# Reordering the SSM output hi/lo splits and the last attention transpose's PSUM copy in the step schedule

A Trainium2 kernel in raw Bass, reviewed for correctness before it was run.

## The reference

~~~python
import math
import jax, jax.numpy as jnp
from jax import lax
import numpy as np
D_MODEL = 1024
BATCH = 1
SEQ = 512
DEPTH = 2
CHUNK = 64
EPS = 1e-6
HEAD_DIM = 64
A_HEADS = 8
A_KV_HEADS = 2
A_WINDOW = 128
A_WIN_CHUNKS = A_WINDOW // CHUNK
A_WIDTH = A_HEADS * HEAD_DIM
N_BUCKETS = 32
MAX_DISTANCE = 128
R_HEADS = 4
R_QK_DIM = 64
R_V_DIM = 128
R_WIDTH = R_HEADS * R_V_DIM
S_HEADS = 8
S_HEAD_DIM = 64
S_D_INNER = S_HEADS * S_HEAD_DIM
S_STATE = 64
S_GROUPS = 2
S_CONV = 4
S_XBC = S_D_INNER + 2 * S_GROUPS * S_STATE
D_MIX = A_WIDTH + R_WIDTH + S_D_INNER
IN_SPLITS = (A_HEADS * HEAD_DIM, A_KV_HEADS * HEAD_DIM, A_KV_HEADS * HEAD_DIM,
             R_HEADS * R_QK_DIM, R_HEADS * R_QK_DIM, R_WIDTH, R_WIDTH,
             S_D_INNER, S_XBC, S_HEADS)
D_IN = sum(IN_SPLITS)
FFN_DIM = 2816
FFN_CONV = 3
kernel_name = 'hybrid_swa_retention_ssd_convffn'
def rms_norm(x, g):
    xf = x.astype(jnp.float32)
    y = xf * lax.rsqrt(jnp.mean(xf * xf, axis=-1, keepdims=True) + EPS)
    return (y * g.astype(jnp.float32)).astype(x.dtype)
def causal_dwconv(x, w, b):
    K = w.shape[0]
    S = x.shape[1]
    xp = jnp.pad(x, ((0, 0), (K - 1, 0), (0, 0)))
    y = b
    for k in range(K):
        y = y + w[k] * xp[:, k:k + S]
    return y
def t5_bucket(rel):
    nb = N_BUCKETS // 2
    n = -rel
    ret = jnp.where(n < 0, nb, 0)
    n = jnp.abs(n)
    max_exact = nb // 2
    nf = jnp.maximum(n, 1).astype(jnp.float32)
    large = max_exact + (jnp.log(nf / max_exact) / math.log(MAX_DISTANCE / max_exact)
                         * (nb - max_exact)).astype(jnp.int32)
    large = jnp.minimum(large, nb - 1)
    return ret + jnp.where(n < max_exact, n, large)
def rotary(x, pos):
    half = x.shape[-1] // 2
    inv = 10000.0 ** (-jnp.arange(half, dtype=jnp.float32) / half)
    ang = pos.astype(jnp.float32)[:, None] * inv[None, :]
    cos = jnp.cos(ang)[None, :, None, :]
    sin = jnp.sin(ang)[None, :, None, :]
    xf = x.astype(jnp.float32)
    x1, x2 = xf[..., :half], xf[..., half:]
    return jnp.concatenate([x1 * cos - x2 * sin, x1 * sin + x2 * cos], axis=-1).astype(x.dtype)
def band_keys(t, nc):
    tp = jnp.pad(t, ((0, 0), (A_WIN_CHUNKS - 1, 0), (0, 0), (0, 0), (0, 0)))
    return jnp.concatenate([tp[:, i:i + nc] for i in range(A_WIN_CHUNKS)], axis=2)
def swa_sink_attention(q, k, v, sinks, attn_bias):
    Bn, S, _ = q.shape
    nc = S // CHUNK
    G = A_HEADS // A_KV_HEADS
    qc = q.reshape(Bn, nc, CHUNK, A_KV_HEADS, G, HEAD_DIM)
    kb = band_keys(k.reshape(Bn, nc, CHUNK, A_KV_HEADS, HEAD_DIM), nc)
    vb = band_keys(v.reshape(Bn, nc, CHUNK, A_KV_HEADS, HEAD_DIM), nc)
    logits = jnp.einsum('bcqhgd,bckhd->bchgqk', qc, kb).astype(jnp.float32) * (HEAD_DIM ** -0.5)
    logits = logits + attn_bias.reshape(A_KV_HEADS, G, CHUNK, A_WIN_CHUNKS * CHUNK)[None, None]
    kchunk = jnp.arange(A_WIN_CHUNKS * CHUNK) // CHUNK
    valid = (jnp.arange(nc)[:, None] + kchunk[None, :] - (A_WIN_CHUNKS - 1)) >= 0
    logits = jnp.where(valid[None, :, None, None, None, :], logits, -1e30)
    sink = jnp.broadcast_to(sinks.astype(jnp.float32).reshape(A_KV_HEADS, G)[None, None, :, :, None, None],
                            logits.shape[:-1] + (1,))
    p = jax.nn.softmax(jnp.concatenate([logits, sink], axis=-1), axis=-1)[..., :-1]
    out = jnp.einsum('bchgqk,bckhd->bcqhgd', p.astype(v.dtype), vb)
    return out.reshape(Bn, S, A_WIDTH)
def retention(q, k, v, g, gn_g):
    Bn, S, _ = q.shape
    nc = S // CHUNK
    pos = jnp.arange(S)
    q = rotary(q.reshape(Bn, S, R_HEADS, R_QK_DIM), pos)
    k = rotary(k.reshape(Bn, S, R_HEADS, R_QK_DIM), pos) * (R_QK_DIM ** -0.5)
    qc = q.reshape(Bn, nc, CHUNK, R_HEADS, R_QK_DIM)
    kc = k.reshape(Bn, nc, CHUNK, R_HEADS, R_QK_DIM)
    vc = v.reshape(Bn, nc, CHUNK, R_HEADS, R_V_DIM)
    log_gamma = jnp.log(1.0 - 2.0 ** (-5.0 - jnp.arange(R_HEADS, dtype=jnp.float32)))
    idx = jnp.arange(CHUNK, dtype=jnp.float32)
    diff = idx[:, None] - idx[None, :]
    decay_in = jnp.exp(log_gamma[:, None, None] * jnp.maximum(diff, 0.0)) * (diff >= 0)
    scores = jnp.einsum('bclhd,bcshd->bchls', qc, kc).astype(jnp.float32) * decay_in[None, None]
    y_in = jnp.einsum('bchls,bcshe->bclhe', scores, vc.astype(jnp.float32))
    k_decay = jnp.exp(log_gamma[:, None] * (CHUNK - 1 - idx)[None, :])
    kv = jnp.einsum('bcshd,bcshe->bchde', kc.astype(jnp.float32) * k_decay.T[None, None, :, :, None],
                    vc.astype(jnp.float32))
    chunk_decay = jnp.exp(log_gamma * CHUNK)[None, :, None, None]
    def step(R, kv_c):
        return chunk_decay * R + kv_c, R
    R0 = jnp.zeros((Bn, R_HEADS, R_QK_DIM, R_V_DIM), jnp.float32)
    _, R_prev = lax.scan(step, R0, jnp.moveaxis(kv, 1, 0))
    R_prev = jnp.moveaxis(R_prev, 0, 1)
    q_decay = jnp.exp(log_gamma[:, None] * (idx + 1.0)[None, :])
    y_cross = jnp.einsum('bclhd,bchde->bclhe', qc.astype(jnp.float32), R_prev) * q_decay.T[None, None, :, :, None]
    y = y_in + y_cross
    mu = jnp.mean(y, axis=-1, keepdims=True)
    var = jnp.mean(jnp.square(y - mu), axis=-1, keepdims=True)
    yn = ((y - mu) * lax.rsqrt(var + EPS)).reshape(Bn, S, R_WIDTH) * gn_g.astype(jnp.float32)
    return (jax.nn.silu(g.astype(jnp.float32)) * yn).astype(v.dtype)
def ssd_mixer(z, xbc, dt_raw, conv_w, conv_b, dt_bias, A_log, D_skip, norm_g):
    Bn, S, _ = z.shape
    nc = S // CHUNK
    HPG = S_HEADS // S_GROUPS
    xbc = jax.nn.silu(causal_dwconv(xbc, conv_w, conv_b))
    xs, Bm, Cm = jnp.split(xbc, [S_D_INNER, S_D_INNER + S_GROUPS * S_STATE], axis=-1)
    xs = xs.reshape(Bn, nc, CHUNK, S_GROUPS, HPG, S_HEAD_DIM).astype(jnp.float32)
    Bm = Bm.reshape(Bn, nc, CHUNK, S_GROUPS, S_STATE).astype(jnp.float32)
    Cm = Cm.reshape(Bn, nc, CHUNK, S_GROUPS, S_STATE).astype(jnp.float32)
    dt = jax.nn.softplus(dt_raw.astype(jnp.float32) + dt_bias.astype(jnp.float32))
    A = -jnp.exp(A_log.astype(jnp.float32))
    dt = dt.reshape(Bn, nc, CHUNK, S_GROUPS, HPG)
    a_cum = jnp.cumsum(dt * A.reshape(S_GROUPS, HPG), axis=2)
    xdt = xs * dt[..., None]
    causal = jnp.tril(jnp.ones((CHUNK, CHUNK), bool))[None, None, :, :, None, None]
    seg = a_cum[:, :, :, None] - a_cum[:, :, None, :]
    Lmat = jnp.exp(jnp.where(causal, seg, -jnp.inf))
    CB = jnp.einsum('bclgn,bcsgn->bclsg', Cm, Bm)
    y_diag = jnp.einsum('bclsgj,bcsgjp->bclgjp', CB[..., None] * Lmat, xdt)
    decay_states = jnp.exp(a_cum[:, :, -1:] - a_cum)
    states = jnp.einsum('bclgn,bclgjp->bcgjpn', Bm, xdt * decay_states[..., None])
    chunk_decay = jnp.exp(a_cum[:, :, -1])
    def step(hs, inp):
        st, dec = inp
        return dec[..., None, None] * hs + st, hs
    h0 = jnp.zeros((Bn, S_GROUPS, HPG, S_HEAD_DIM, S_STATE), jnp.float32)
    _, h_prev = lax.scan(step, h0, (jnp.moveaxis(states, 1, 0), jnp.moveaxis(chunk_decay, 1, 0)))
    h_prev = jnp.moveaxis(h_prev, 0, 1)
    y_off = jnp.einsum('bclgn,bcgjpn->bclgjp', Cm, h_prev) * jnp.exp(a_cum)[..., None]
    y = y_diag + y_off + D_skip.astype(jnp.float32).reshape(S_GROUPS, HPG)[:, :, None] * xs
    y = y.reshape(Bn, S, S_D_INNER)
    yg = (y * jax.nn.silu(z.astype(jnp.float32))).reshape(Bn, S, S_GROUPS, S_D_INNER // S_GROUPS)
    yg = yg * lax.rsqrt(jnp.mean(yg * yg, axis=-1, keepdims=True) + EPS)
    return (yg.reshape(Bn, S, S_D_INNER) * norm_g.astype(jnp.float32)).astype(z.dtype)
def conv_ffn(h, w_up, conv_w, conv_b, w_down):
    u = h @ w_up
    a, b = jnp.split(u, 2, axis=-1)
    a = causal_dwconv(a, conv_w, conv_b)
    return (jax.nn.silu(a) * b) @ w_down
def setup_inputs(seed: int = 0) -> dict:
    key = jax.random.key(seed)
    ks = jax.random.split(key, 20)
    f32 = jnp.float32
    def nrm(k, shape, s):
        return jax.random.normal(k, shape, f32) * s
    x = nrm(ks[0], (BATCH, SEQ, D_MODEL), 1.0)
    w_in = nrm(ks[1], (DEPTH, D_MODEL, D_IN), D_MODEL ** -0.5)
    w_out = nrm(ks[2], (DEPTH, D_MIX, D_MODEL), D_MIX ** -0.5)
    norm_mix_g = 1.0 + nrm(ks[3], (DEPTH, D_MODEL), 0.02)
    norm_ffn_g = 1.0 + nrm(ks[4], (DEPTH, D_MODEL), 0.02)
    final_norm_g = 1.0 + nrm(ks[5], (D_MODEL,), 0.02)
    rel_bias = nrm(ks[6], (N_BUCKETS, A_HEADS), 0.5)
    attn_sinks = nrm(ks[7], (DEPTH, A_HEADS), 0.5)
    ret_gn_g = 1.0 + nrm(ks[8], (DEPTH, R_WIDTH), 0.02)
    ssm_conv_w = nrm(ks[9], (DEPTH, S_CONV, S_XBC), S_CONV ** -0.5)
    ssm_conv_b = nrm(ks[10], (DEPTH, S_XBC), 0.01)
    dt0 = jnp.exp(jax.random.uniform(ks[11], (DEPTH, S_HEADS), f32, math.log(1e-3), math.log(1e-1)))
    ssm_dt_bias = dt0 + jnp.log(-jnp.expm1(-dt0))
    ssm_A_log = jnp.log(jax.random.uniform(ks[12], (DEPTH, S_HEADS), f32, 1.0, 16.0))
    ssm_D = 1.0 + nrm(ks[13], (DEPTH, S_HEADS), 0.1)
    ssm_norm_g = 1.0 + nrm(ks[14], (DEPTH, S_D_INNER), 0.02)
    ffn_w_up = nrm(ks[15], (DEPTH, D_MODEL, 2 * FFN_DIM), D_MODEL ** -0.5)
    ffn_conv_w = nrm(ks[16], (DEPTH, FFN_CONV, FFN_DIM), FFN_CONV ** -0.5)
    ffn_conv_b = nrm(ks[17], (DEPTH, FFN_DIM), 0.01)
    ffn_w_down = nrm(ks[18], (DEPTH, FFN_DIM, D_MODEL), FFN_DIM ** -0.5)
    return {'x': x, 'w_in': w_in, 'w_out': w_out, 'norm_mix_g': norm_mix_g,
            'norm_ffn_g': norm_ffn_g, 'final_norm_g': final_norm_g, 'rel_bias': rel_bias,
            'attn_sinks': attn_sinks, 'ret_gn_g': ret_gn_g, 'ssm_conv_w': ssm_conv_w,
            'ssm_conv_b': ssm_conv_b, 'ssm_dt_bias': ssm_dt_bias, 'ssm_A_log': ssm_A_log,
            'ssm_D': ssm_D, 'ssm_norm_g': ssm_norm_g, 'ffn_w_up': ffn_w_up,
            'ffn_conv_w': ffn_conv_w, 'ffn_conv_b': ffn_conv_b, 'ffn_w_down': ffn_w_down}
def reference(x, w_in, w_out, norm_mix_g, norm_ffn_g, final_norm_g, rel_bias, attn_sinks,
              ret_gn_g, ssm_conv_w, ssm_conv_b, ssm_dt_bias, ssm_A_log, ssm_D, ssm_norm_g,
              ffn_w_up, ffn_conv_w, ffn_conv_b, ffn_w_down):
    offs = [int(o) for o in np.cumsum(IN_SPLITS)[:-1]]
    qi = jnp.arange(CHUNK)
    kj = jnp.arange(A_WIN_CHUNKS * CHUNK)
    rel = kj[None, :] - (A_WIN_CHUNKS - 1) * CHUNK - qi[:, None]
    attn_bias = jnp.transpose(rel_bias[t5_bucket(rel)], (2, 0, 1)).astype(jnp.float32)
    for l in range(DEPTH):
        h = rms_norm(x, norm_mix_g[l])
        aq, ak, av, rq, rk, rv, rg, sz, sxbc, sdt = jnp.split(h @ w_in[l], offs, axis=-1)
        ya = swa_sink_attention(aq, ak, av, attn_sinks[l], attn_bias)
        yr = retention(rq, rk, rv, rg, ret_gn_g[l])
        ys = ssd_mixer(sz, sxbc, sdt, ssm_conv_w[l], ssm_conv_b[l], ssm_dt_bias[l],
                       ssm_A_log[l], ssm_D[l], ssm_norm_g[l])
        x = x + jnp.concatenate([ya, yr, ys], axis=-1) @ w_out[l]
        h = rms_norm(x, norm_ffn_g[l])
        x = x + conv_ffn(h, ffn_w_up[l], ffn_conv_w[l], ffn_conv_b[l], ffn_w_down[l])
    return rms_norm(x, final_norm_g)
_drawn_inputs = setup_inputs
def setup_inputs(seed=0):
    import zlib
    import numpy as np
    out = dict(_drawn_inputs(seed))
    spreads = {}
    factors = {'norm_ffn_g': 2.763,
     'final_norm_g': 19.777,
     'attn_sinks': 184.208,
     'ret_gn_g': 5.254,
     'ssm_conv_b': 5.392,
     'ssm_norm_g': 3.806,
     'ffn_conv_b': 8.0,
     'rel_bias': 2.868}
    for name, (base, spread) in spreads.items():
        noise = np.random.default_rng([zlib.crc32(name.encode()), seed]).standard_normal(out[name].shape)
        drawn = base * np.exp(spread * noise) if base else spread * noise
        out[name] = __import__('jax').numpy.asarray(drawn.astype(out[name].dtype))
    for name, factor in factors.items():
        out[name] = (out[name] * factor).astype(out[name].dtype)
    return out
~~~

## The kernel before

This version passed the check below.

Parts that the change does not touch are left out, as marked.

~~~python
import math
import concourse.bass as bass
from concourse import mybir
from contextlib import ExitStack
DEPTH = 2
D, S, P = 1024, 512, 128
KD = D // P
FFN = 2816
FT = FFN // P
HALVES = ((0, 12), (12, 10))
BLK = 128
NB = S // BLK
CH = 64
NCH = S // CH
EPS = 1e-6
NEG = -1e30
TINY = 1e-30
SLOTS = 4
POOL_SQUARES = 2
FIRST_LOADS = "x0 w0 x1 w1 x2 x3 w2 x4 x5 w3 x6 x7".split()
WARM = 6
U_CONV, U_K, U_V, U_Q, U_RK, U_RQ, U_RV = (0, 1, 2, 3, 5, 7), 4, 6, 8, 12, 14, 16
GROUP = 4
CONV_ORDER = (0, 1, 2, 5, 3, 7)
TOKEN_GROUPS = (U_RK, U_RV)
U_Z, U_RG = (20, 21, 22, 23), (24, 25, 26, 27)
N_IN = 28
U_OUT = N_IN
U_UP = [U_OUT + 24, 0]
U_DN = [U_UP[0] + 2 * HALVES[0][1], 0]
U_UP[1] = U_DN[0] + 8
U_DN[1] = U_UP[1] + 2 * HALVES[1][1]
N_UNITS = U_DN[1] + 8
N_EV = N_UNITS - 2
def unit_tiles():
    return [8] * N_IN + [4] * 24 + [8] * 24 + [12] * 8 + [8] * 20 + [10] * 8
def segments():
    units, unit_end = [None] * GROUP, [5, 6, 7, 11]
    pack_end = {0: 1, 1: 2, 2: 3, 3: 4, 4: 8, 5: 9, 6: 10, 7: 11}
    at, n = GROUP * KD, 11
    for u, tiles in enumerate(unit_tiles()[GROUP:], GROUP):
        if u in TOKEN_GROUPS:
            for k in range(SLOTS):
                pack_end[at // 4 + k] = n + 1 + k
                pack_end[at // 4 + SLOTS + k] = n + 8 + k
            units += [None] * GROUP
            unit_end += [n + 5, n + 6, n + 7, n + 11]
            at, n = at + GROUP * KD, n + 11
        if len(units) > u:
            continue
        runs, k = [], 0
        while k < tiles:
            m = min(4 - at % 4, tiles - k)
            n += 1
            runs.append((at // 4, at % 4, k, m))
            at, k = at + m, k + m
            pack_end[(at - 1) // 4] = n
        units.append(runs)
        unit_end.append(n)
    return units, unit_end, [pack_end[i] for i in range(at // 4)], n
SEGS, UNIT_END, PACK_END, N_SEGS = segments()
N_PACKS = len(PACK_END)
SEG0 = 5
SCHEDULE = (
    "G0 G1 G2 G3 H0 H1 NORM DT L0 U0 DX L1 U1 L2 L3 TT TK D4 U2 DTB D5 D6 DTC U3 CR D7 CX D8 CM BC TOL D9 SA0 D10 D11 SB0 SA1 "
    "GQ0 GQ1 GQ2 GQ3 SB1 SA2 LQ0 QE0 LQ1 QE1 LQ2 QE2 LQ3 QE3 SB2 SA3 GV0 GV1 AS0 GV2 GV3 SB3 AE0 AX0 "
    "LV0 VE0 LV1 VE1 LV2 VE2 AT0 AS1 LV3 AE1 VE3 D20 AX1 AV0 D21 ZM0 ZM1 AT1 AS2 AE2 D22 AX2 AV1 SN0 ZM2 "
    "D23 AT2 SX0 ZM3 AS3 AE3 D24 AX3 AV2 SN1 D25 SX1 D26 AT3 D27 AV3 "
    "RT0 D28 RA0 RT1 D29 RB0 RA1 RT2 D30 RQ0 RB1 RA2 RT3 D31 RQ1 RB2 RA3 D32 RQ2 RB3 D33 RQ3 D34 RN0 RM0 "
    "D35 RX0 D36 RL0 RX1 D37 RL1 D38 RX2 D39 RL2 RX3 D40 RL3 D41 D42 D43 D44 D45 D46 D47 D48 D49 D50 D51"
).split()
def step_of(name):
    head = name.rstrip("0123456789")
    return head, int(name[len(head):]) if len(name) > len(head) else 0
BANKS = {
    "NORM": (1,), "DT": (5,), "TK": (4,), "CM": (4, 5), "BC": (0, 2, 3), "SA": (0,), "SB": (1, 4, 5),
    "AS": (0, 1, 4), "AT": (2, 3), "AV": (5,), "SN": (4,),
    "RT": (0,), "RA": (1, 2), "RB": (3, 4, 5), "RN": (0, 1), "RM": (2, 3),
}
def banks_of(name):
    if name == "FNORM":
        return BANKS["NORM"]
    return BANKS[name] if name in BANKS else BANKS.get(step_of(name)[0], ())
def bank_uses():
    count, number = [0] * 6, {}
    for name in SCHEDULE + ["FNORM"]:
        head, idx = step_of(name)
        banks = banks_of(name)
        for i, b in enumerate(banks):
            if idx == NB - 1 and (head, b) in (("SB", 1), ("RB", 5)):
                continue
            number[(name, i)] = count[b]
            count[b] += 1
    return number, count
BANK_USE, BANK_TOTAL = bank_uses()
ACT_LINKS = 5
DVE_LINKS = 86
KB = 256
OFF = {}
def lay(name, at, size):
    OFF[name] = (at, at + size)
    return at + size
_a = lay("xs", 0, 8 * KB)
_a = lay("bc", _a, 4 * KB)
_a = lay("xdt", _a, 2 * KB)
_a = lay("xdec", _a, 2 * KB)
_a = lay("lm", _a, 8 * KB)
_a = lay("cs", _a, 4 * KB)
_a = lay("hst", _a, 2 * KB)
_a = lay("btok", _a, S)
_a = lay("cbm", _a, 2 * S)
_a = lay("dts", _a, S)
_a = lay("crows", _a, 2 * P)
_a = lay("aq", _a, 8 * KB)
_a = lay("ak", _a, CH + S)
_a = lay("av", _a, CH + S)
_a = lay("vwin", _a, 4 * P)
_a = lay("lg", _a, 4 * KB)
_a = lay("pt", _a, 4 * KB)
_a = lay("rk", _a, 4 * KB)
_a = lay("rq", _a, 4 * KB)
ARENA = _a
lay("relh", OFF["lg"][0], 8 + 191)
lay("relt", OFF["lg"][0] + KB, 191)
lay("vtok", OFF["xdec"][0], 8 * KB)
lay("kd", OFF["xdt"][0], KB)
lay("qd", OFF["xdt"][0] + KB, KB)
lay("qk", OFF["rk"][0], 8 * KB)
lay("qkt", OFF["cs"][0], 4 * KB)
assert OFF["qk"][1] == OFF["rq"][1]
lay("rpt", OFF["bc"][0], 2 * KB)
lay("rst", OFF["bc"][0] + 2 * KB, KB)
lay("ry", OFF["aq"][0], 8 * KB)
lay("sg", OFF["xs"][0], 8 * KB)
# ... lines 135 to 142 left out
def build(nc, a, out):
    f32, f32r = mybir.dt.float32, mybir.dt.float32r
    ALU, ACT, AX = mybir.AluOpType, mybir.ActivationFunctionType, mybir.AxisListType
    with ExitStack() as ctx:
        def sb(name, shape, dt=f32):
            return ctx.enter_context(nc.sbuf_tensor(name, shape, dt))
        def sem(name):
            return ctx.enter_context(nc.semaphore(name))
# ... lines 151 to 175 left out
        scratch = nc.dram_tensor("rel_scratch", (8, 64 * 192), f32, kind="Internal").ap()
        cum_rows = nc.dram_tensor("cum_rows", (8, S), f32, kind="Internal").ap()
        exp_rows = nc.dram_tensor("exp_rows", (8, S), f32, kind="Internal").ap()
# ... lines 179 to 207 left out
        dense = [ctx.enter_context(nc.psum_tensor(f"dense{i}", [P, 512], f32)) for i in range(2)]
        M = [ctx.enter_context(nc.psum_tensor(f"mix{i}", [P, 512], f32)) for i in range(6)]
# ... lines 210 to 356 left out
        def _(act):
# ... lines 358 to 395 left out
            for name in FIRST_LOADS:
# ... lines 397 to 400 left out
                else:
                    act.wait_ge(raw_loaded[i], 16)
                    nc.scalar.activation(w_hi[:, i, :], w_raw[:, i, :], ACT.Copy).then_inc(hi_ready, 1)
                if i >= POOL_SQUARES and name[0] == "x":
                    first_square(i)
            act.wait_ge(p_loaded, 16)
            with act.Fori(0, DEPTH) as l:
# ... lines 408 to 426 left out
                for name in SCHEDULE:
# ... lines 428 to 442 left out
                            hi_to({1: 11, 2: 13, 3: 19}[n])
                        conv_silu(n)
                    elif step == "D":
                        awaited = n in U_CONV + U_Z + U_RG or n >= U_OUT + 16
                        hi_to(SEGS[n][-1][0] + 2)
                        if awaited:
                            hi_to(SEGS[n][-1][0] + SLOTS)
                        unit = l * N_EV + n + 1
                        if n in U_CONV:
                            hi_to(2 * n + 7)
                            conv_silu(n)
                        elif n in U_Z:
                            t = U_Z.index(n)
                            act.wait_ge(evac, unit)
                            zt = pad[:, n % 2, 3:3 + S]
                            nc.scalar.activation(zt, zt, ACT.Silu).then_inc(z_silu, 1)
                        elif n in U_RG:
                            t = U_RG.index(n)
                            act.wait_ge(evac, unit)
                            act.wait_ge(s_lo, l * 4 + t + 1)
                            nc.scalar.activation(sg[:, t, :], pad[:, n % 2, 3:3 + S], ACT.Silu)\
                                .then_inc(g_silu, 1)
                        elif n >= U_OUT + 16:
                            norm_tile(l * 2 + 1, n - U_OUT - 16, unit)
                    elif step == "TK":
                        act.wait_ge(dt_in, l + 1)
                        link(nc.scalar.activation(dt_e[:, :], dt_v[:, :], ACT.Abs))
                        nc.scalar.activation(exp_a[:, :], par["alog"][:, bass.ds(l * 8, 8)], ACT.Exp)
                        nc.scalar.activation(dt_e[:, :], dt_e[:, :], ACT.Exp, scale=-1.0).then_inc(dt_exp, 1)
                    elif step == "DTB":
                        act.wait_ge(dt_one, l + 1)
                        nc.scalar.activation(dt_u[:, :], dt_u[:, :], ACT.Ln).then_inc(dt_ln, 1)
                    elif step == "CR":
                        hi_to(21)
                        act.wait_ge(m_ready[5], ready("CM", 1, l))
                        nc.scalar.activation(crows[:, 0, :], M[5][:, 0:P], ACT.Copy).then_inc(rows_done, 1)
                        nc.scalar.activation(crows[:, 1, :], M[5][:, 0:P], ACT.Exp).then_inc(m_free[5], 1)
                    elif step == "TOL":
                        act.wait_ge(wdec_in, l + 1)
                        nc.scalar.activation(wdec[:, :], wdec[:, :], ACT.Exp).then_inc(wdec_exp, 1)
                        lb = lastb[:, :].rearrange("p (b h) -> p b h", h=8)
                        for g in range(2):
                            rows = slice(64 * g, 64 * g + 64)
                            nc.scalar.activation(cdec[rows, :, :], lb[rows, :, 4 * g:4 * g + 4], ACT.Exp)\
                                .then_inc(cdec_done, 1)
                    elif step == "BC":
                        act.wait_ge(m_ready[0], ready(name, 0, l))
                        nc.scalar.activation(btok, M[0][:, :], ACT.Copy).then_inc(m_free[0], 1)
                    elif step == "SA":
                        if n < 2:
                            hi_to(23 + 4 * n)
                        for g in range(2):
                            act.wait_ge(l_in, l * 8 + 2 * n + g + 1)
                            lm = lms[:, n % 2, g]
                            nc.scalar.activation(lm, lm, ACT.Exp).then_inc(l_exp, 1)
                    elif step == "ZM":
                        act.wait_ge(yg_done, l * 4 + n + 1)
                        if n >= 2:
                            act.wait_ge(m_ready[4], ready("SN0", 0, l))
                        nc.scalar.activation(sq[:, n % 2, :], xs[:, n, :], ACT.Square).then_inc(z_sq, 1)
                    elif step == "SN":
                        act.wait_ge(m_ready[4], ready(name, 0, l))
                        nc.scalar.activation(rs[:, :], M[4][:, :], ACT.Ln, scale=1.0 / 256,
                                             bias=par["eps"][:, 0:1]).then_inc(m_free[4], 1)
                        act.wait_ge(m_free[4], ready(name, 0, l) + 1)
                        nc.scalar.activation(rs[:, :], rs[:, :], ACT.Exp, scale=-0.5).then_inc(grs, 1)
                    elif step == "SX":
                        for t in (2 * n, 2 * n + 1):
                            act.wait_ge(gn_done, l * 4 + t + 1)
                            split_from(m_hi[:, t, :], xs[:, t, :], s_hi)
                    elif step == "AS":
                        act.wait_ge(m_ready[4], ready(name, 2, l))
                        nc.scalar.activation(vwin[:, n % 2, :, :], M[4][:, 0:2 * P].rearrange(
                            "p (c d) -> p c d", c=2), ACT.Copy).then_inc(m_free[4], 1)
                    elif step == "AE":
                        act.wait_ge(lg_in, l * 4 + n + 1)
                        link(nc.scalar.activation(sk[:, :], sk[:, :], ACT.Exp))
                        nc.scalar.activation(lg, lg, ACT.Exp).then_inc(lg_exp, 1)
                    elif step == "AT":
                        for c in range(2):
                            act.wait_ge(m_ready[2 + c], ready(name, c, l))
                            nc.scalar.activation(pt[:, c, :], M[2 + c][:, :], ACT.Copy).then_inc(m_free[2 + c], 1)
                    elif step == "AV":
                        b = banks_of(name)[0]
                        act.wait_ge(m_ready[b], ready(name, 0, l))
                        for c in range(2):
                            src = M[b][:, 256 * c:256 * c + 256].rearrange("p (t q) -> p t q", t=4)
                            split_from(m_hi[:, 4:8, CH * (2 * n + c):CH * (2 * n + c) + CH], src, a_hi)
                    elif step == "RT":
                        act.wait_ge(m_ready[0], ready(name, 0, l))
                        nc.scalar.activation(qkt[:, n % 2], bank(0, 4), ACT.Copy).then_inc(m_free[0], 1)
                    elif step == "RB":
                        for j in range(2):
                            act.wait_ge(m_ready[3 + j], ready(name, j, l))
                            dst = ar("ry", 2, 2)[:, :, j, BLK * n:BLK * n + BLK]
                            nc.scalar.activation(dst, M[3 + j][:, 0:2 * P].rearrange("p (t s) -> p t s", t=2),
                                                 ACT.Copy).then_inc(m_free[3 + j], 1)
                        c = slice(BLK * n, BLK * n + BLK)
                        for j in range(2):
                            act.wait_ge(m_free[3 + j], ready(name, j, l) + 1)
                        nc.scalar.activation(rsq[:, :, c], ry[:, :, c], ACT.Square).then_inc(r_sq, 1)
                        act.wait_ge(r_sq, l * NB + n + 1)
                        nc.scalar.activation(m_hi[:, 8:12, c], rsq[:, :, c], ACT.Copy).then_inc(r_sqh, 1)
                    elif step == "RM":
                        where = [("RN0", 0), ("RN0", 1), ("RM0", 0), ("RM0", 1)]
                        for t, (name, i) in enumerate(where):
                            act.wait_ge(m_ready[t], ready(name, i, l))
                            nc.scalar.activation(rs4[t], M[t][:, :], ACT.Ln, scale=1.0 / P,
                                                 bias=par["eps"][:, 0:1]).then_inc(m_free[t], 1)
                        hi_to(packs[0] + 1)
                        for t, (name, i) in enumerate(where):
                            act.wait_ge(m_free[t], ready(name, i, l) + 1)
                            nc.scalar.activation(rs4[t], rs4[t], ACT.Exp, scale=-0.5).then_inc(r_rs, 1)
                    elif step == "RX":
                        act.wait_ge(rn_done, l * 4 + n + 1)
                        split_from(m_hi[:, 8 + n, :], ry[:, n, :], r_hi)
                for half, (g0, ng) in enumerate(HALVES):
                    p0 = SEGS[U_UP[half]][0][0]
                    hi_to(p0 + 3)
                    if half == 0:
                        rms(1, "FNORM", l)
                        nc.scalar.preload_act_table(ACT.Silu)
                    e0 = UNIT_END[U_UP[half] - 1]
                    with act.Fori(0, ng) as i:
                        fi = l * FT + g0 + i
                        for s in (0, 1):
                            hi_pack(s, p0 // SLOTS + 1 + i, e0 + i * 4 + s + 1)
                        act.wait_ge(evac, l * N_EV + (U_UP[half] + 1) + i * 2)
                        nc.scalar.activation(fy, fpad[:, 2:2 + S], ACT.Identity,
                                             scale=par["fconv"][:, bass.ds(fi * 4 + 2, 1)],
                                             bias=par["fconv"][:, bass.ds(fi * 4 + 3, 1)])\
                            .then_inc(f_scaled, 1)
                        act.wait_ge(f_conv, fi + 1)
                        nc.scalar.activation(fs, fy, ACT.Silu).then_inc(f_silu, 1)
                        for s in (2, 3):
                            hi_pack(s, p0 // SLOTS + 1 + i, e0 + i * 4 + s + 1)
                        act.wait_ge(f_prod, fi + 1)
                        nc.scalar.activation(m_hi[:, bass.ds(i, 1), :], fg.unsqueeze(1), ACT.Copy)\
                            .then_inc(f_hi, 1)
                    packs[0] = p0 + 4 * ng + 4
                    for n in range(U_DN[half], U_DN[half] + 8):
                        hi_to(SEGS[n][-1][0] + 2)
                        if half == 1 and n < U_DN[1] + KD - 1:
                            norm_tile(l * 2 + 2, n - U_DN[1], l * N_EV + n + 1)
                act.wait_ge(evac, l * N_EV + (N_UNITS - 1) + 1)
                square_tile(l * 2 + 2, KD - 1)
                with act.If(l < DEPTH - 1):
# ... lines 590 to 594 left out
        def _(dve):
            V = nc.vector
# ... lines 597 to 625 left out
            def first_sum(o):
# ... lines 627 to 629 left out
                if o > 1:
                    dve.wait_ge(ssq_added, o - 1)
                src = sq[:, o % 2, :] if o < POOL_SQUARES or o >= KD - 2 else sq0[:, o, :]
                V.tensor_tensor(ssq[:, :] if o == KD - 1 else M[0][:, :],
                                ssq[:, :] if o == 1 else M[0][:, :], src, ALU.add).then_inc(ssq_added, 1)
# ... lines 635 to 650 left out
            with dve.Fori(0, DEPTH) as l:
# ... lines 652 to 672 left out
                for name in SCHEDULE:
# ... lines 674 to 688 left out
                    elif step == "D":
# ... lines 690 to 692 left out
                        if n in U_RG[2:]:
                            dve.wait_ge(g_silu, l * 4 + n - U_RG[2] + 1)
                        if n in U_CONV or n >= U_RV and n < N_IN:
                            dst = row
                        elif n == U_K:
# ... lines 698 to 750 left out
                    elif step == "CX":
                        dve.wait_ge(m_ready[4], ready("CM", 0, l))
                        link(V.tensor_copy(tok[:, 32:64], M[4][:, 0:32]))
                        V.tensor_copy(lastb[:, :], M[4][:, 32:64]).then_inc(m_free[4], 1)
                        dve.wait_ge(m_free[4], ready("CM", 0, l) + 1)
                        V.tensor_tensor(wdec[:, :], lastb[:, :], tok[:, 32:64], ALU.subtract).then_inc(wdec_in, 1)
                    elif step == "TOL":
                        dve.wait_ge(wdec_exp, l + 1)
                        link(V.tensor_tensor(wdec[:, :], wdec[:, :], tok[:, 0:32], ALU.mult))
                        for g in range(2):
                            dve.wait_ge(m_ready[2 + g], ready("BC", 1 + g, l))
                            V.tensor_tensor(cbm[:, g], bank(2 + g, NB), consts["causal"][:, :].unsqueeze(1)
                                            .broadcast_to([P, NB, P]), ALU.mult).then_inc(m_free[2 + g], 1)
                    elif step == "SA":
                        def heads(t, at):
                            return t[:, at:at + 8].unsqueeze(2).broadcast_to([P, 8, 64])
                        dve.wait_ge(m_ready[0], ready(name, 0, l))
                        xt = bank(0, 8)
                        V.tensor_tensor(xdt.rearrange("p (h d) -> p h d", h=8), xt, heads(tok, 8 * n), ALU.mult)
                        V.tensor_tensor(xdec.rearrange("p (h d) -> p h d", h=8), xt, heads(wdec, 8 * n),
                                        ALU.mult).then_inc(m_free[0], 1)
                        dve.wait_ge(bc_loaded[n % 2], (l * 2 + n // 2 + 1) * 16)
                        for g in range(2):
                            for j in range(4):
                                at = 32 + 8 * n + 4 * g + j
                                seg = lms[:, n % 2, g, j, :]
                                ins = V.tensor_scalar(seg, seg, tok[:, at:at + 1], 0.0, ALU.subtract, ALU.min)
                            ins.then_inc(l_in, 1)
                        if n:
                            dve.wait_ge(ec_loaded[n % 2], l * (64 if n % 2 else 32) + (64 if n == 3 else 32))
                            cs = css[:, n % 2]
                            V.tensor_tensor(cs, cs, bcT[:, 1, BLK * n:BLK * n + BLK].unsqueeze(1)
                                            .broadcast_to([P, 4, P]), ALU.mult).then_inc(cs_done, 1)
                        for g in range(2):
                            dve.wait_ge(l_exp, l * 8 + 2 * n + g + 1)
                            dve.wait_ge(m_free[2 + g], ready("BC", 1 + g, l) + 1)
                            lm = lms[:, n % 2, g]
                            V.tensor_tensor(lm, lm, cbm[:, g, n, :].unsqueeze(1).broadcast_to([P, 4, P]),
                                            ALU.mult).then_inc(lm_done, 1)
                    elif step == "SB":
                        last = n == NB - 1
                        if not last:
                            dve.wait_ge(m_ready[1], ready(name, 0, l))
                            new = hst[:, (n + 1) % 2, :]
                            if n == 0:
                                V.tensor_copy(new, M[1][:, 0:256]).then_inc(m_free[1], 1)
                            else:
                                dve.wait_ge(cdec_done, l * 2 + 2)
                                link(V.tensor_tensor(new.rearrange("p (j d) -> p j d", j=4),
                                                     hst[:, n % 2, :].rearrange("p (j d) -> p j d", j=4),
                                                     cdec[:, n, :].unsqueeze(2).broadcast_to([P, 4, 64]),
                                                     ALU.mult))
                                V.tensor_tensor(new, new, M[1][:, 0:256], ALU.add).then_inc(m_free[1], 1)
                        for g in range(2):
                            dve.wait_ge(m_ready[4 + g], ready(name, 1 + g, l))
                            for j in range(2):
                                t = 2 * g + j
                                c = xs[:, t, BLK * n:BLK * n + BLK]
                                ins = V.scalar_tensor_tensor(c, c, dvec[:, bass.ds(l, 1), t],
                                                             M[4 + g][:, P * j:P * j + P], ALU.mult, ALU.add)
                                ins.then_inc(y_sum if j == 0 else m_free[4 + g], 1)
                    elif step == "SX":
                        dve.wait_ge(grs, l * 2 + n + 1)
                        for t in (2 * n, 2 * n + 1):
                            V.scalar_tensor_tensor(xs[:, t, :], xs[:, t, :], par["sng"][:, bass.ds(l * 4 + t, 1)],
                                                   rs[:, :], ALU.mult, ALU.mult).then_inc(gn_done, 1)
                        for t in (2 * n, 2 * n + 1):
                            dve.wait_ge(s_hi, l * 4 + t + 1)
                            dve.wait_ge(gn_done, l * 4 + t + 1)
                            lo_from(m_lo[:, t, :], xs[:, t, :], m_hi[:, t, :], s_lo)
                    elif step == "AS":
                        if n == 0:
                            dve.wait_ge(bias_loaded, 16 * 8)
                        else:
                            dve.wait_ge(m_ready[3], ready(f"AT{n - 1}", 1, l))
                        for g in range(2):
                            dve.wait_ge(m_ready[g], ready(name, g, l))
                            b2 = bias[:, 2 * g:2 * g + 2, :].rearrange("p m k -> p (m k)")
                            V.scalar_tensor_tensor(
                                lg[:, 512 * g:512 * g + 512].rearrange("p (c k) -> p c k", c=2),
                                bank(g, 2), 64.0 ** -0.5, b2.unsqueeze(1).broadcast_to([P, 2, 256]),
                                ALU.mult, ALU.add).then_inc(m_free[g], 1)
                        dve.wait_ge(m_free[0], ready(name, 0, l) + 1)
                        dve.wait_ge(m_free[1], ready(name, 1, l) + 1)
                        if n == 0:
                            none = lg.rearrange("p (g c m k) -> p g c m k", g=2, c=2, m=2)[:, :, 0, :, 0:CH]
                            link(V.memset(none, NEG))
                        l3 = lg.rearrange("p (r k) -> p r k", k=P)
                        link(V.tensor_reduce(mx[:, :], l3, AX.X, ALU.max))
                        snk = sinks[:, bass.ds(l, 1), :].rearrange("p o (g m) -> p (o g) m", g=2)\
                            .unsqueeze(2).broadcast_to([P, 2, 2, 2])
                        m4 = mx[:, :].rearrange("p (g c m) -> p g c m", g=2, c=2)
                        link(V.tensor_tensor(m4, m4, snk, ALU.max))
                        V.tensor_tensor(sk[:, :].rearrange("p (g c m) -> p g c m", g=2, c=2), snk, m4, ALU.subtract)
                        V.tensor_tensor(l3, l3, mx[:, :].unsqueeze(2).broadcast_to([P, 8, P]),
                                        ALU.subtract).then_inc(lg_in, 1)
                    elif step == "AX":
                        l3 = lg.rearrange("p (r k) -> p r k", k=P)
                        dve.wait_ge(lg_exp, l * 4 + n + 1)
                        link(V.tensor_reduce(den[:, :], l3, AX.X, ALU.add))
                        link(V.tensor_tensor(den[:, :], den[:, :], sk[:, :], ALU.add))
                        link(V.reciprocal(den[:, :], den[:, :]))
                        V.tensor_tensor(l3, l3, den[:, :].unsqueeze(2).broadcast_to([P, 8, P]),
                                        ALU.mult).then_inc(p_done, 1)
                    elif step == "AV":
                        av_bank = banks_of(name)[0]
                        for c in range(2):
                            dve.wait_ge(a_hi, l * 8 + 2 * n + c + 1)
                            at = CH * (2 * n + c)
                            src = M[av_bank][:, 256 * c:256 * c + 256].rearrange("p (t q) -> p t q", t=4)
                            if c == 0:
                                dve.wait_ge(a_hi, l * 8 + 2 * n + 2)
                            V.tensor_tensor(m_lo[:, 4:8, at:at + CH], src,
                                            m_hi[:, 4:8, at:at + CH].bitcast(f32), ALU.subtract)\
                                .then_inc(m_free[av_bank] if c else a_lo, 1)
                    elif step == "QE":
                        if n == 0:
                            dve.wait_ge(late_loaded, 16)
                        if n:
                            dve.wait_ge(rot_done, l * 4 + n)
                        dve.wait_ge(run_done, l * N_SEGS + (SEG0 + UNIT_END[U_RK + n]))
                        src = token_banks[n][:, :].rearrange("p (h d) -> p h d", h=8)
                        dst = qk[:, n, :].rearrange("p (h d) -> p h d", h=8)
                        tmp = rot[:, :].rearrange("p (h d) -> p h d", h=8)
                        cos, sin = (consts[c].rearrange("p (b d) -> p b d", b=NB)[:, n, :].unsqueeze(1)
                                    for c in ("cos", "sin"))
                        V.scalar_tensor_tensor(dst, src, rstdc[:, n:n + 1], cos.broadcast_to([P, 8, 64]),
                                               ALU.mult, ALU.mult)
                        V.scalar_tensor_tensor(tmp[:, :, 0:32], src[:, :, 32:64], rstdc[:, n:n + 1],
                                               sin[:, :, 0:32].broadcast_to([P, 8, 32]), ALU.mult, ALU.mult)
                        V.scalar_tensor_tensor(tmp[:, :, 32:64], src[:, :, 0:32], rstdc[:, n:n + 1],
                                               sin[:, :, 32:64].broadcast_to([P, 8, 32]),
                                               ALU.mult, ALU.mult).then_inc(evac, 1)
# ... lines 884 to 938 left out
                for half, (g0, ng) in enumerate(HALVES):
# ... lines 940 to 965 left out
                    for n in range(U_DN[half], U_DN[half] + 8):
                        o = n - U_DN[half]
                        dve.wait_ge(run_done, l * N_SEGS + (SEG0 + UNIT_END[n]))
                        V.tensor_tensor(x[:, o, :], dense[n % 2][:, :], x[:, o, :], ALU.add).then_inc(evac, 1)
                        if half == 1 and o:
                            low_tile(l * 2 + 2, o - 1)
                        if half == 1 and 1 < o < KD - 1:
                            sum_tile(l * 2 + 2, o - 1)
                with dve.If(l < DEPTH - 1):
# ... lines 975 to 983 left out
        def _(pe):
            T = nc.tensor
# ... lines 986 to 1008 left out
            def unit(bankno, number, runs, src_hi, src_lo, wait_for_tile=None):
# ... lines 1010 to 1012 left out
                for slot, pack, t0, k0, m in runs:
                    if wait_for_tile is not None and k0 + m - 1 == last and m > 1:
                        last_run(d, runs[-1], src_hi, src_lo, wait_for_tile)
                        continue
# ... lines 1017 to 1045 left out
            with pe.Fori(0, DEPTH) as l:
# ... lines 1047 to 1101 left out
                def token_pack(u, k):
                    pe.wait_ge(hi_ready, l * N_PACKS + 2 * u + k + 1)
                    for t in range(NB):
                        if k == 0 and u == U_RK and t < 2:
                            take("AT0", t, l)
                        elif k == 0:
# ... lines 1108 to 1128 left out
                for name in SCHEDULE:
# ... lines 1130 to 1146 left out
                    elif step == "D":
                        if n < N_IN:
                            dense_unit(n, h_src)
                        else:
# ... lines 1151 to 1153 left out
                            elif n == N_IN + 8:
                                pe.wait_ge(m_free[5], ready("AV3", 0, l) + 1)
                            dense_unit(n, m_src(4 * part), ret_tile if n == N_IN + 16 else None)
                    elif step == "NORM":
# ... lines 1158 to 1206 left out
                    elif step == "SB":
# ... lines 1208 to 1219 left out
                        for g in range(2):
                            take(name, 1 + g, l)
                            for jj in range(4):
                                h, tt, hh = 4 * g + jj, jj // 2, jj % 2
                                d = M[4 + g][64 * hh:64 * hh + 64, P * tt:P * tt + P]
                                ins = mm(d, xdt[:, 64 * h:64 * h + 64], lms[:, n % 2, g, jj, :], tt == 0, n == 0 and tt == 1)
                            if n == 0:
                                ins.then_inc(m_ready[4 + g], 1)
# ... lines 1228 to 1240 left out
                    elif step == "AS":
# ... lines 1242 to 1244 left out
                        for c in range(2):
                            ch = 2 * n + c
                            for m in range(2):
                                at = 256 * c + P * m
                                for g in range(2):
                                    r = slice(64 * g, 64 * g + 64)
                                    ins = mm(M[g][:, at:at + P], aq[r, ch, P * m:P * m + P],
                                             ak[r, CH * ch:CH * ch + P])
                                    if c == 1 and m == 1:
                                        ins.then_inc(m_ready[g], 1)
                        take(name, 2, l)
# ... lines 1256 to 1258 left out
                        ins.then_inc(m_ready[4], 1)
                    elif step == "AT":
                        pe.wait_ge(p_done, l * 4 + n + 1)
                        if n == 0:
# ... lines 1263 to 1271 left out
                    elif step == "AV":
                        av_bank = banks_of(name)[0]
                        take(name, 0, l)
                        for c in range(2):
                            pe.wait_ge(m_free[2 + c], ready(f"AT{n}", c, l) + 1)
                            for g in range(2):
                                r = slice(64 * g, 64 * g + 64)
# ... lines 1279 to 1297 left out
                    elif step == "RB":
                        pe.wait_ge(qd_done, l * NB + n + 1)
                        pe.wait_ge(evac, l * N_EV + U_RV + NB)
                        for j in range(2):
                            take(name, j, l)
                            for t in range(2):
                                h = 2 * t + j
                                ins = mm(M[3 + j][:, P * t:P * t + P], vtok[:, n, h, :], rpt[:, h, :],
                                         t == 0, n == 0 and t == 1)
                            if n == 0:
                                ins.then_inc(m_ready[3 + j], 1)
# ... lines 1309 to 1331 left out
                for half, (g0, ng) in enumerate(HALVES):
                    p0 = SEGS[U_UP[half]][0][0]
                    def up(u, i):
                        runs = [(2 * u + s, l * N_PACKS + (p0 + 2 * u + s) + i * 4, 0, 4 * s, 4) for s in range(2)]
                        unit(u, l * N_EV + (U_UP[half] - 2 + u) + i * 2, runs, *h_src,
                             h_tile(l * 2 + 1) if half == 0 and u == 0 else None)
                    def g_tile(k):
                        if k in (0, ng - 1):
# ... lines 1340 to 1358 left out
CONSTS = {"ident": P, "ones": P, "sel": 8, "causal": P, "cos": 64 * NB, "sin": 64 * NB,
          "decin": 4 * P, "qdec": 2 * P, "kdec": 4, "gch": 2}
PARAMS = {"g": (2 * DEPTH + 1) * KD, "sconv": DEPTH * 30, "sng": DEPTH * 4, "gng": DEPTH * 4,
          "fconv": DEPTH * FT * 4, "D": DEPTH * 4, "sinks": DEPTH * 4, "dtb": DEPTH * 8, "alog": DEPTH * 8, "eps": 1}
N_CONST_LOADS = 1
G_COLS = PARAMS["g"]
EARLY = sum(CONSTS[n] for n in ("ident", "ones", "sel", "causal"))
# ... lines 1366 to 1371 left out
def constants():
# ... lines 1373 to 1380 left out
    ang = np.tile(ang.astype(np.float64), (2, 1)).reshape(64, NB, P).transpose(2, 1, 0)
# ... lines 1382 to 1441 left out
def lay_out(i):
# ... lines 1443 to 1466 left out
    for n, v in (("dtb", "ssm_dt_bias"), ("alog", "ssm_A_log")):
        p[n] = np.tile(arr(v).reshape(1, -1), (P, 1))
# ... lines 1469 to 1471 left out
def kernel(**inputs):
# ... lines 1473 to 1478 left out
    a = {n: nc.dram_tensor("in_" + n, v.shape, f32, kind="ExternalInput").ap() for n, v in arrays.items()}
    out = nc.dram_tensor("out_y", (KD, P, S), f32, kind="ExternalOutput").ap()
# ... lines 1481 to 1485 left out
~~~

## The change

The step SX did two things: it applied the gated norm on the Vector engine, then ran a Scalar/Vector exchange that split the result into m_hi and m_lo. The change leaves the norm in SX and moves the split into a new step SL, so other work can run between the two halves. It also gives the Scalar engine's copy of the last transposed probability block its own step, AC3. That step sits ahead of SL1 and D26 in the Scalar engine's order, so pt is filled as soon as the transpose is ready.

~~~diff
--- before.py
+++ after.py
@@ -64,9 +64,9 @@
 SCHEDULE = (
     "G0 G1 G2 G3 H0 H1 NORM DT L0 U0 DX L1 U1 L2 L3 TT TK D4 U2 DTB D5 D6 DTC U3 CR D7 CX D8 CM BC TOL D9 SA0 D10 D11 SB0 SA1 "
     "GQ0 GQ1 GQ2 GQ3 SB1 SA2 LQ0 QE0 LQ1 QE1 LQ2 QE2 LQ3 QE3 SB2 SA3 GV0 GV1 AS0 GV2 GV3 SB3 AE0 AX0 "
     "LV0 VE0 LV1 VE1 LV2 VE2 AT0 AS1 LV3 AE1 VE3 D20 AX1 AV0 D21 ZM0 ZM1 AT1 AS2 AE2 D22 AX2 AV1 SN0 ZM2 "
-    "D23 AT2 SX0 ZM3 AS3 AE3 D24 AX3 AV2 SN1 D25 SX1 D26 AT3 D27 AV3 "
+    "D23 AT2 SX0 ZM3 SL0 AS3 AE3 D24 AX3 AV2 SN1 D25 SX1 AC3 SL1 D26 AT3 D27 AV3 "
     "RT0 D28 RA0 RT1 D29 RB0 RA1 RT2 D30 RQ0 RB1 RA2 RT3 D31 RQ1 RB2 RA3 D32 RQ2 RB3 D33 RQ3 D34 RN0 RM0 "
     "D35 RX0 D36 RL0 RX1 D37 RL1 D38 RX2 D39 RL2 RX3 D40 RL3 D41 D42 D43 D44 D45 D46 D47 D48 D49 D50 D51"
 ).split()
 def step_of(name):
@@ -505,9 +505,9 @@
                         nc.scalar.activation(rs[:, :], M[4][:, :], ACT.Ln, scale=1.0 / 256,
                                              bias=par["eps"][:, 0:1]).then_inc(m_free[4], 1)
                         act.wait_ge(m_free[4], ready(name, 0, l) + 1)
                         nc.scalar.activation(rs[:, :], rs[:, :], ACT.Exp, scale=-0.5).then_inc(grs, 1)
-                    elif step == "SX":
+                    elif step == "SL":
                         for t in (2 * n, 2 * n + 1):
                             act.wait_ge(gn_done, l * 4 + t + 1)
                             split_from(m_hi[:, t, :], xs[:, t, :], s_hi)
                     elif step == "AS":
@@ -517,11 +517,11 @@
                     elif step == "AE":
                         act.wait_ge(lg_in, l * 4 + n + 1)
                         link(nc.scalar.activation(sk[:, :], sk[:, :], ACT.Exp))
                         nc.scalar.activation(lg, lg, ACT.Exp).then_inc(lg_exp, 1)
-                    elif step == "AT":
+                    elif step == "AC" or step == "AT" and n < NB - 1:
                         for c in range(2):
-                            act.wait_ge(m_ready[2 + c], ready(name, c, l))
+                            act.wait_ge(m_ready[2 + c], ready(f"AT{n}", c, l))
                             nc.scalar.activation(pt[:, c, :], M[2 + c][:, :], ACT.Copy).then_inc(m_free[2 + c], 1)
                     elif step == "AV":
                         b = banks_of(name)[0]
                         act.wait_ge(m_ready[b], ready(name, 0, l))
@@ -813,8 +813,9 @@
                         dve.wait_ge(grs, l * 2 + n + 1)
                         for t in (2 * n, 2 * n + 1):
                             V.scalar_tensor_tensor(xs[:, t, :], xs[:, t, :], par["sng"][:, bass.ds(l * 4 + t, 1)],
                                                    rs[:, :], ALU.mult, ALU.mult).then_inc(gn_done, 1)
+                    elif step == "SL":
                         for t in (2 * n, 2 * n + 1):
                             dve.wait_ge(s_hi, l * 4 + t + 1)
                             dve.wait_ge(gn_done, l * 4 + t + 1)
                             lo_from(m_lo[:, t, :], xs[:, t, :], m_hi[:, t, :], s_lo)
~~~

## The check

The check is the build for the chip, then a run in the instruction-level simulator with its race detector on. The run must end, and the outputs must be finite and agree with the reference within bounds. The ways it can end:

A. it passes
B. a data race: two accesses to the same memory (SBUF, PSUM or DRAM) that nothing orders, a PSUM bank conflict among them
C. a semaphore race: a wait that different increments can meet, or an increment or clear that is not ordered with a wait and can change what the wait sees
D. deadlock or hang: instructions wait on each other for ever, whether the build finds the cycle, the simulator stops, or the run times out
E. NaN or inf turns up in an output or on the way
F. wrong values: finite, but they differ from the reference by more than the check allows
G. a read of memory that was never written or still holds another tile's data, or an access out of bounds
H. the build refuses the kernel: no space, an operand or instruction that the hardware rules do not allow, or a check of the builder such as low-precision accumulation
I. the chip stops the program with an error

## The review, before the run

**Schedule bookkeeping.** `step_of` gives ("SL", n) and ("AC", 3). Neither head is in `BANKS`, so `banks_of` returns () and `bank_uses` numbers every bank use as before. AC3 must wait under the name that owns the banks, and it does: `ready(f"AT{n}", c, l)`. With `step == "AT" and n < NB - 1` covering n = 0, 1, 2 and AC covering n = 3, each copy runs once per layer. `m_free[2]` and `m_free[3]` keep their counts. The moved code contains no `link`, so `ACT_LINKS` and `DVE_LINKS` still hold.

**Deadlock at AC3 (least trusted place).** ACT now blocks before SL1 and D26 on a result that PE produces only after D25, D26 and AT3. DVE then blocks in SL1 on `s_hi`. PE must therefore get through D26 and AT3 without anything that ACT or DVE does later.
- Weights for unit 26: unit 25 is in `U_RG`, so ACT's D25 runs `hi_to(SEGS[n][-1][0] + SLOTS)`. Unit 26 occupies the two packs after unit 25's last one. Both are converted before AC3, whether the limit is inclusive (+4) or exclusive (+3).
- That `hi_to` needs at most unit 25's own segments to finish, and PE runs D25 first.
- Bank `dense[0]`: unit 24 used it, and DVE's D24 evacuation precedes SL1. D25's evacuation also precedes it.
- AT3: it needs `p_done` = l*4+4 from AX3, which DVE runs before D25. Banks 2 and 3 were freed by ACT's AT2 copy.
- The low halves of the weights are computed in code that is not shown. The visible DVE down-projection loop does not compute them, and no visible dependence leads from them to SL1.

PE therefore reaches AT3, ACT runs AC3 and SL1, and DVE leaves SL1. PE's AV3 needs AC3's `m_free`, which comes in time.

**Deadlock at SL0.** ACT order is ZM3, SL0. DVE order is SX0, ZM3, SL0. ACT's ZM3 waits for `yg_done` and for SN0's `m_ready[4]`, neither of which needs SL0. AS3 follows on both sides, and AE3 on ACT.

**sg over xs.** `sg` lies on `xs`. ACT's D24 to D27 wait for `s_lo` = l*4+1 to l*4+4. SL0 supplies 1 and 2 before D24, and SL1 supplies 3 and 4 before D26. D25 needs only 2, so it does not depend on SL1. DVE's low split waits for `s_hi`, so the `s_lo` wait covers both readers of each tile.

**rs reuse.** SN1 overwrites `rs`, which DVE's SX0 reads. ACT's SL0 still precedes SN1 and waits for `gn_done` = l*4+2, so both reads have finished. SL1 waits for l*4+4 before the next writer.

**xs and sq.** SX1 writes tiles 2 and 3 only after `grs`, which follows the squares through SN1. ZM3's reuse of `sq[:, 1]` is still guarded by SN0's `m_ready[4]`.

**pt.** AC3 overwrites what PE's AV2 read. ACT's AV2 step waits for AV2's `m_ready` and comes earlier in its order, so the copy is ordered.

**m_hi and m_lo.** The writes for tiles 0 to 3 move later, still ahead of D28 on ACT and DVE. Nothing in the change touches the consumer's wait. Each SL adds two to `s_hi` and two to `s_lo`, four per layer, matching `l * 4 + t + 1`. Each of these semaphores still has one incrementing engine.

**PSUM.** No bank gains a new reader. Each AT bank is still written by PE, copied once by ACT and taken again after `m_free`. The Trainium skill's PSUM page calls for guarding by bank and quadrant, and these whole-bank semaphores do that.

**Numerics, shapes, build.** Operands, dtypes, access patterns and arithmetic are identical. No memory is newly read before it is written. SX on ACT and AT3 on ACT now match no branch, as intended.

The remaining doubt is a hidden GpSimd or PE wait that closes the loop through AC3.

Chances: A 89%, B 3%, C 1%, D 4%, E 0.5%, F 1%, G 0.5%, H 0.5%, I 0.5%.

Forecast: A

## The result

The version passed the check. It also gave the right result on a Trainium2 chip.

## An earlier try

An earlier version of this change deadlocked:

~~~text
DeadlockException: Deadlock detected!
simulate(): machine quiescent with 23 timeline(s) still parked — deadlock:
  core 0 I-1295: parked on SemWait { wait: SyncWait { sync_type: semaphore, id: 172, ant_name: Some("ssd_lo"), wait_mode: sem_ge_reg, wait_value: None, wait_reg: Some("Activation_tmp_1151") }, receive_overhead_ns: 8 }
  core 0 I-1297: parked on DeviceAcquire { device: Engine { engine: Activation, component: WAIT_STAGE }, role: OTHER, parts: DeviceParts { mask: 65535, mode: 0 } }
  core 0 I-3266: parked on SemWait { wait: SyncWait { sync_type: semaphore, id: 171, ant_name: Some("ssd_hi"), wait_mode: sem_ge_reg, wait_value: None, wait_reg: Some("DVE_tmp_2898") }, receive_overhead_ns: 11 }
  core 0 I-5456: parked on DeviceAcquire { device: Engine { engine: PE, component: WAIT_STAGE }, role: OTHER, parts: DeviceParts { mask: 65535, mode: 0 } }
  core 0 I-5456: parked on SemWait { wait: SyncWait { sync_type: semaphore, id: 117, ant_name: Some("mix2_free"), wait_mode: sem_ge_reg, wait_value: None, wait_reg: Some("PE_tmp_5453") }, receive_overhead_ns: 29 }
[cut]
~~~

From that version to this one:

~~~diff
--- before.py
+++ after.py
@@ -59,19 +59,19 @@
         unit_end.append(n)
     return units, unit_end, [pack_end[i] for i in range(at // 4)], n
 SEGS, UNIT_END, PACK_END, N_SEGS = segments()
 N_PACKS = len(PACK_END)
 SEG0 = 5
 SCHEDULE = (
     "G0 G1 G2 G3 H0 H1 NORM DT L0 U0 DX L1 U1 L2 L3 TT TK D4 U2 DTB D5 D6 DTC U3 CR D7 CX D8 CM BC TOL D9 SA0 D10 D11 SB0 SA1 "
     "GQ0 GQ1 GQ2 GQ3 SB1 SA2 LQ0 QE0 LQ1 QE1 LQ2 QE2 LQ3 QE3 SB2 SA3 GV0 GV1 AS0 GV2 GV3 SB3 AE0 AX0 "
     "LV0 VE0 LV1 VE1 LV2 VE2 AT0 AS1 LV3 AE1 VE3 D20 AX1 AV0 D21 ZM0 ZM1 AT1 AS2 AE2 D22 AX2 AV1 SN0 ZM2 "
-    "D23 AT2 SX0 ZM3 SL0 AS3 AE3 D24 AX3 AV2 SN1 D25 SX1 D26 AT3 SL1 D27 AV3 "
+    "D23 AT2 SX0 ZM3 SL0 AS3 AE3 D24 AX3 AV2 SN1 D25 SX1 AC3 SL1 D26 AT3 D27 AV3 "
     "RT0 D28 RA0 RT1 D29 RB0 RA1 RT2 D30 RQ0 RB1 RA2 RT3 D31 RQ1 RB2 RA3 D32 RQ2 RB3 D33 RQ3 D34 RN0 RM0 "
     "D35 RX0 D36 RL0 RX1 D37 RL1 D38 RX2 D39 RL2 RX3 D40 RL3 D41 D42 D43 D44 D45 D46 D47 D48 D49 D50 D51"
 ).split()
 def step_of(name):
     head = name.rstrip("0123456789")
     return head, int(name[len(head):]) if len(name) > len(head) else 0
 BANKS = {
     "NORM": (1,), "DT": (5,), "TK": (4,), "CM": (4, 5), "BC": (0, 2, 3), "SA": (0,), "SB": (1, 4, 5),
     "AS": (0, 1, 4), "AT": (2, 3), "AV": (5,), "SN": (4,),
@@ -512,21 +512,21 @@
                             split_from(m_hi[:, t, :], xs[:, t, :], s_hi)
                     elif step == "AS":
                         act.wait_ge(m_ready[4], ready(name, 2, l))
                         nc.scalar.activation(vwin[:, n % 2, :, :], M[4][:, 0:2 * P].rearrange(
                             "p (c d) -> p c d", c=2), ACT.Copy).then_inc(m_free[4], 1)
                     elif step == "AE":
                         act.wait_ge(lg_in, l * 4 + n + 1)
                         link(nc.scalar.activation(sk[:, :], sk[:, :], ACT.Exp))
                         nc.scalar.activation(lg, lg, ACT.Exp).then_inc(lg_exp, 1)
-                    elif step == "AT":
+                    elif step == "AC" or step == "AT" and n < NB - 1:
                         for c in range(2):
-                            act.wait_ge(m_ready[2 + c], ready(name, c, l))
+                            act.wait_ge(m_ready[2 + c], ready(f"AT{n}", c, l))
                             nc.scalar.activation(pt[:, c, :], M[2 + c][:, :], ACT.Copy).then_inc(m_free[2 + c], 1)
                     elif step == "AV":
                         b = banks_of(name)[0]
                         act.wait_ge(m_ready[b], ready(name, 0, l))
                         for c in range(2):
                             src = M[b][:, 256 * c:256 * c + 256].rearrange("p (t q) -> p t q", t=4)
                             split_from(m_hi[:, 4:8, CH * (2 * n + c):CH * (2 * n + c) + CH], src, a_hi)
                     elif step == "RT":
                         act.wait_ge(m_ready[0], ready(name, 0, l))
~~~

## Which parts matter

Each of these was run through the same check:

- the change without its part at lines 68 to 68 (from `"D23 AT2 SX0 ZM3 AS3 AE3 D24 AX3 AV2 SN1 D25 SX1 D26 AT3 D27 AV3 "`) of the kernel before: deadlocked ("DeadlockException: Deadlock detected! / simulate(): machine quiescent with 7 timeline(s) still parked — deadlock: /   core 0 I-1244: parked on SemWait { wait: SyncWait { sync_type: semaphore, id: 172, ant_name: Some("ssd_lo"), wait_mode: sem_ge_reg, wait_value: None, wait_reg: Some("Activation_tmp_1046") }, receive_overhead_ns: 8 }")
- the change without its part at lines 509 to 509 (from `elif step == "SX":`) of the kernel before: passed the check
- the change without its part at lines 521 to 523 (from `elif step == "AT":`) of the kernel before: passed the check

## Why

The change avoids the earlier try's deadlock because of where SL1 stands. The tool's names `ssd_lo`, `ssd_hi` and `mix2_free` are read here as `s_lo`, `s_hi` and `m_free[2]`; the lines that name these semaphores are left out above.

**SL1 before D26.** On ACT, D24 to D27 write `sg` over `xs` and first run `act.wait_ge(s_lo, l * 4 + t + 1)`. With t = 0 to 3 the values are l*4+1 to l*4+4. SL0 supplies the first two increments and SL1 the last two.

- This version: ACT reaches SL1 before D26. Its `split_from(m_hi[:, t, :], xs[:, t, :], s_hi)` lets DVE's SL1 pass `dve.wait_ge(s_hi, l * 4 + t + 1)` and raise `s_lo` to l*4+4. D26 and D27 are then served.
- Earlier try: the order was "D26 AT3 SL1". On ACT the waiter, D26, comes first in code order; the holder, ACT's own SL1, comes after it. D26 needs l*4+3, which only DVE's SL1 can supply. DVE's SL1 needs `s_hi` from the ACT step that cannot start. The log agrees: ACT is parked on `ssd_lo` and DVE on `ssd_hi`. PE on `mix2_free` fits AV3, whose AT3 copy on ACT also lay after D26.

The run without lines 521 to 523 separates the two corrections. There ACT copies AT3 after D26 as before, and AC3 matches no ACT branch. It passed, so moving SL1 ahead of D26 was enough; AC3 is not what removes the deadlock.

**AC3.** ACT waits here for PE's AT3 before it does SL1. PE's order is D25, D26, AT3. ACT's D25 has already run `hi_to(SEGS[n][-1][0] + SLOTS)`, which covers the two packs of unit 26. DVE's evacuations of units 24 and 25 come before its SL1. PE can therefore reach AT3 while DVE is held in SL1. The hidden weight waits were a doubt, and the passing run shows that they close no cycle.

The wait must be `ready(f"AT{n}", c, l)`. AC has no entry in `BANKS`, so `BANK_USE` has no number for "AC3". Using `name` there would most likely fail at build (not run; the body of `ready` is left out).

**pt.** AC3 overwrites what PE's AV2 read. PE's AV2 precedes its AT3, and ACT's AV2 step waits for AV2's `m_ready` before AC3.

**rs.** SX0 reads `rs` on DVE, and ACT's SN1 rewrites it. ACT's SL0 stands before SN1 and waits for `gn_done` to reach l*4+2.

**The schedule and the branches together.** Without the schedule edit, no step named SL exists, so in the visible code nothing increments `s_hi` or `s_lo`. ACT's D24 is the first in the visible code to wait for `s_lo`, and the run deadlocked on `ssd_lo`. Without the ACT rename at line 509, ACT does the high split at SX and DVE the low split at SL. That is only earlier on ACT, and it passed.

**Not settled.** No run leaves out the DVE branch split alone. The runs say nothing of speed, so whether AC3 or the ACT rename gains time is open.

## On a chip

This version also gave the right result on a Trainium2 chip, so the simulator pass was borne out for that run. In general a simulator pass leaves real timing open: the Trainium skill's PSUM page says that colliding accesses to one bank and quadrant raise an error and can return wrong data. In the visible code ACT copies each AT bank after a wait on `m_ready` and then raises `m_free`, for which PE's AV waits; most of PE's own AT step is left out.

## The review in hindsight

The forecast, A, was right. The step that decided it was the count under `sg` over `xs`: "SL0 supplies 1 and 2 before D24, and SL1 supplies 3 and 4 before D26." The earlier try broke exactly that, with SL1 after D26, and it deadlocked.

The trace of AC3 also held. It named unit 26's packs, `dense[0]`, the evacuations of units 24 and 25 and AX3's `p_done`, and it left the hidden weight waits as a stated doubt.

One point was left out. Calling AC3 the least trusted place was fair, since hidden code bears on it, but the review treated SL1 against D26 as a count that protects a shared buffer. It did not say that swapping those two steps closes a cycle through ACT's own program order. The run without lines 521 to 523 passed, so the copy can stay at AT3 and the check still passes, while SL1 cannot stand after D26.

## What to carry to other kernels

When a two-engine exchange is split off and moved in an in-order schedule, list every wait on the semaphore it finally raises, and keep the exchange ahead of the first wait that needs its share. Count this on each engine, because the engine that starts the exchange may itself be the one that waits for its end. When a fix makes two edits, a run with one left out shows whether the other alone removes the hang. Work moved to a new step name needs that name in the schedule: here the branches without the entry deadlocked.
